# A change to a kernel

A Trainium2 kernel in Tile. Each change is traced through the code before it is run; then its result is given, and at the end why.

## The reference

~~~python
import jax
import jax.numpy as jnp
from jax import lax
import numpy as np
D_MODEL = 1024
BATCH = 1
SEQ = 512
DEPTH = 2
CHUNK = 64
N_META = 16
N_HEADS_A = 8
HEAD_DIM = 64
D_A = N_HEADS_A * HEAD_DIM
N_IDX_HEADS = 8
IDX_DIM = HEAD_DIM
TOPK_MAX = 256
POOL_WINDOWS = (2, 4, 8, 16)
N_POOL_GROUPS = len(POOL_WINDOWS)
D_B = D_MODEL // 2
POOL_GROUP_DIM = D_B // N_POOL_GROUPS
Q_BLOCK = 128
ROPE_THETA = 10000.0
EPS = 1e-6
NEG_INF = -1e30
IN_WIDTHS = (D_A, HEAD_DIM, HEAD_DIM, D_A, D_B, D_B, N_IDX_HEADS * IDX_DIM, IDX_DIM, N_IDX_HEADS, 2 * D_MODEL)
D_IN = sum(IN_WIDTHS)
kernel_name = 'hybrid_dsa_pool_gated_block'
def rms_norm(x, g):
    xf = x.astype(jnp.float32)
    y = xf * lax.rsqrt(jnp.mean(xf * xf, axis=-1, keepdims=True) + EPS)
    return (y * g.astype(jnp.float32)).astype(x.dtype)
def rope_tables(length, dim):
    inv_freq = 1.0 / (ROPE_THETA ** (jnp.arange(0, dim, 2, dtype=jnp.float32) / dim))
    ang = jnp.arange(length, dtype=jnp.float32)[:, None] * inv_freq[None, :]
    ang = jnp.concatenate([ang, ang], axis=-1)
    return jnp.cos(ang), jnp.sin(ang)
def apply_rope(x, cos, sin):
    half = x.shape[-1] // 2
    xf = x.astype(jnp.float32)
    rot = jnp.concatenate([-xf[..., half:], xf[..., :half]], axis=-1)
    return (xf * cos + rot * sin).astype(x.dtype)
def chunk_id(pos):
    return jnp.where(pos < N_META, 0, 1 + (pos - N_META) // CHUNK)
def indexer_sparse_attention(q, k, v, q_idx, k_idx, w_idx, k_top):
    B, T = q.shape[0], q.shape[1]
    n_blk = -(-T // Q_BLOCK)
    t_pad = n_blk * Q_BLOCK
    def to_blocks(a):
        a = jnp.pad(a, [(0, 0), (0, t_pad - T)] + [(0, 0)] * (a.ndim - 2))
        return jnp.moveaxis(a.reshape((B, n_blk, Q_BLOCK) + a.shape[2:]), 1, 0)
    key_chunk = chunk_id(jnp.arange(T))
    query_chunk = chunk_id(jnp.arange(t_pad)).reshape(n_blk, Q_BLOCK)
    k_idx_f = k_idx.astype(jnp.float32)
    idx_scale = (N_IDX_HEADS ** -0.5) * (IDX_DIM ** -0.5)
    attn_scale = HEAD_DIM ** -0.5
    gather = jax.vmap(lambda table, ids: table[ids])
    def one_block(args):
        qb, qib, wib, qcb = args
        s = jnp.einsum('bqhd,bkd->bqhk', qib.astype(jnp.float32), k_idx_f)
        score = jnp.einsum('bqhk,bqh->bqk', jax.nn.relu(s), wib.astype(jnp.float32) * idx_scale)
        visible = key_chunk[None, :] <= qcb[:, None]
        score = jnp.where(visible[None], score, NEG_INF)
        _, sel = lax.top_k(score, k_top)
        valid = key_chunk[sel] <= qcb[None, :, None]
        kg = gather(k, sel)
        vg = gather(v, sel)
        logits = jnp.einsum('bqhd,bqkd->bqhk', qb, kg).astype(jnp.float32) * attn_scale
        logits = jnp.where(valid[:, :, None, :], logits, NEG_INF)
        p = jax.nn.softmax(logits, axis=-1).astype(vg.dtype)
        return jnp.einsum('bqhk,bqkd->bqhd', p, vg)
    out = lax.map(one_block, (to_blocks(q), to_blocks(q_idx), to_blocks(w_idx), query_chunk))
    return jnp.moveaxis(out, 0, 1).reshape(B, t_pad, N_HEADS_A, HEAD_DIM)[:, :T]
def multiscale_pool(u, pool_w, pool_b, pool_s):
    B, T, C = u.shape
    G = POOL_GROUP_DIM
    uf = u.astype(jnp.float32)
    cs = jnp.concatenate([jnp.zeros((B, 1, C), jnp.float32), jnp.cumsum(uf, axis=1)], axis=1)
    t1 = jnp.arange(1, T + 1, dtype=jnp.float32)
    means = []
    for g, w in enumerate(POOL_WINDOWS):
        csg = cs[..., g * G:(g + 1) * G]
        lag = jnp.concatenate([jnp.zeros((B, w, G), jnp.float32), csg[:, :T + 1 - w]], axis=1)
        cnt = jnp.minimum(t1, float(w))
        means.append((csg[:, 1:] - lag[:, 1:]) / cnt[None, :, None])
    pooled = (jnp.concatenate(means, axis=-1) - uf).astype(u.dtype).reshape(B, T, N_POOL_GROUPS, G)
    mixed = jnp.einsum('btgc,gcd->btgd', pooled, pool_w) + pool_b.reshape(N_POOL_GROUPS, G)
    return mixed.reshape(B, T, C) * pool_s
def hybrid_layer(x, norm_g, w_in, qn_g, kn_g, pool_w, pool_b, pool_s, w_a, w_b, w_out, cos, sin, k_top):
    B, T, _ = x.shape
    h = rms_norm(x, norm_g)
    proj = jnp.einsum('btd,de->bte', h, w_in)
    q, k, v, gate_a, u_b, gate_b, q_idx, k_idx, w_idx, merge = jnp.split(
        proj, np.cumsum(IN_WIDTHS)[:-1].tolist(), axis=-1)
    cos_h, sin_h = cos[:, None, :], sin[:, None, :]
    q = apply_rope(rms_norm(q.reshape(B, T, N_HEADS_A, HEAD_DIM), qn_g), cos_h, sin_h)
    k = apply_rope(rms_norm(k, kn_g), cos, sin)
    q_idx = apply_rope(q_idx.reshape(B, T, N_IDX_HEADS, IDX_DIM), cos_h, sin_h)
    k_idx = apply_rope(k_idx, cos, sin)
    attn = indexer_sparse_attention(q, k, v, q_idx, k_idx, w_idx, k_top).reshape(B, T, D_A)
    y_a = jnp.einsum('bte,ed->btd', attn * jax.nn.silu(gate_a), w_a)
    pooled = multiscale_pool(u_b, pool_w, pool_b, pool_s)
    y_b = jnp.einsum('bte,ed->btd', pooled * jax.nn.silu(gate_b), w_b)
    g_a, g_b = jnp.split(jax.nn.sigmoid(merge), 2, axis=-1)
    return x + jnp.einsum('btd,de->bte', g_a * y_a + g_b * y_b, w_out)
def setup_inputs(seed: int = 0) -> dict:
    key = jax.random.key(seed)
    ks = jax.random.split(key, 12)
    def nrm(k, shape, scale):
        return scale * jax.random.normal(k, shape, jnp.float32)
    return {
        'x': nrm(ks[0], (BATCH, SEQ, D_MODEL), 1.0),
        'meta_tokens': nrm(ks[1], (N_META, D_MODEL), 1.0),
        'norm_gain': 1.0 + nrm(ks[2], (DEPTH, D_MODEL), 0.05),
        'w_in': nrm(ks[3], (DEPTH, D_MODEL, D_IN), D_MODEL ** -0.5),
        'q_norm_gain': 1.0 + nrm(ks[4], (DEPTH, HEAD_DIM), 0.05),
        'k_norm_gain': 1.0 + nrm(ks[5], (DEPTH, HEAD_DIM), 0.05),
        'pool_w': nrm(ks[6], (DEPTH, N_POOL_GROUPS, POOL_GROUP_DIM, POOL_GROUP_DIM), POOL_GROUP_DIM ** -0.5),
        'pool_b': nrm(ks[7], (DEPTH, D_B), 0.02),
        'pool_scale': 1.0 + nrm(ks[8], (DEPTH, D_B), 0.1),
        'w_branch_a': nrm(ks[9], (DEPTH, D_A, D_MODEL), D_A ** -0.5),
        'w_branch_b': nrm(ks[10], (DEPTH, D_B, D_MODEL), D_B ** -0.5),
        'w_out': nrm(ks[11], (DEPTH, D_MODEL, D_MODEL), D_MODEL ** -0.5),
    }
def reference(x, meta_tokens, norm_gain, w_in, q_norm_gain, k_norm_gain, pool_w, pool_b, pool_scale,
              w_branch_a, w_branch_b, w_out):
    B, S, _ = x.shape
    k_top = min(TOPK_MAX, S // 4)
    meta = jnp.broadcast_to(meta_tokens.astype(x.dtype)[None], (B, N_META, D_MODEL))
    h = jnp.concatenate([meta, x], axis=1)
    T = S + N_META
    cos, sin = rope_tables(T, HEAD_DIM)
    for l in range(DEPTH):
        h = hybrid_layer(h, norm_gain[l], w_in[l], q_norm_gain[l], k_norm_gain[l], pool_w[l], pool_b[l],
                         pool_scale[l], w_branch_a[l], w_branch_b[l], w_out[l], cos, sin, k_top)
    return h[:, N_META:]
_drawn_inputs = setup_inputs
def setup_inputs(seed=0):
    import zlib
    import numpy as np
    out = dict(_drawn_inputs(seed))
    spreads = {}
    factors = {'q_norm_gain': 8.0, 'k_norm_gain': 8.0, 'pool_b': 6.016}
    for name, (base, spread) in spreads.items():
        noise = np.random.default_rng([zlib.crc32(name.encode()), seed]).standard_normal(out[name].shape)
        drawn = base * np.exp(spread * noise) if base else spread * noise
        out[name] = jnp.asarray(drawn.astype(out[name].dtype))
    for name, factor in factors.items():
        out[name] = (out[name] * factor).astype(out[name].dtype)
    return out
~~~

## The kernel

This version passes the check below. Parts that the changes do not touch are left out, as marked.

~~~python
from collections import deque
from contextlib import ExitStack, nullcontext
import concourse.bass as bass
import concourse.tile as tile
from concourse import mybir
from concourse._compat import with_exitstack
F32 = mybir.dt.float32
F32R = mybir.dt.float32r
AF = mybir.ActivationFunctionType
OP = mybir.AluOpType
AX = mybir.AxisListType
D = 1024
KT = D // 128
T = 528
# ... lines 15 to 22 left out
HB = 272
NCOL = 968
LB = 6
# ... lines 26 to 38 left out
LEAD = 5
# ... lines 40 to 42 left out
class Metered:
    def __init__(self, engine, cost):
        self.engine, self.cost, self.us = engine, cost, 0.0
    def __getattr__(self, name):
        fn = getattr(self.engine, name)
        def call(*a, **k):
            self.us += self.cost(name, *a)
            return fn(*a, **k)
        return call
def cols(ap):
# ... lines 53 to 56 left out
def pe_cost(name, out, a, b):
    if name == "transpose":
        return 0.082 if a.dtype == F32R else 0.107
    n = cols(b)
# ... lines 61 to 63 left out
def dve_cost(name, out, a=None, *rest):
    if name == "memset":
        return 0.1
    n = max(cols(out), cols(a))
    return 0.15 + n * (0.00052 if name in ("tensor_copy", "tensor_scalar") else 0.00104)
@with_exitstack
def tile_block(ctx: ExitStack, tc: tile.TileContext, x, meta, w_in, pool_w, w_a, w_b, w_out, rows, hgain, c_tab, out):
    nc = tc.nc
    act, gp = nc.scalar, nc.gpsimd
    pe, dve = Metered(nc.tensor, pe_cost), Metered(nc.vector, dve_cost)
    one = ctx.enter_context(tc.tile_pool(name="one", bufs=1))
    wpool = ctx.enter_context(tc.tile_pool(name="wpool", bufs=2))
    tmp = ctx.enter_context(tc.tile_pool(name="tmp", bufs=2))
    psum = ctx.enter_context(tc.tile_pool(name="psum", bufs=4, space=bass.MemoryType.PSUM))
    ctx.enter_context(tc.manual_schedule(engines={mybir.EngineType.PE, mybir.EngineType.DVE}))
    def f(ap):
        return ap.bitcast(F32)
# ... lines 81 to 83 left out
    def w_rows(w, c0, cols):
        return w.rearrange("(k p) e -> p k e", p=128)[:, :, c0:c0 + cols]
    chunks = []
    mixed, by_dma = set(), set()
    for l in range(2):
        wi = w_rows(w_in[l], 0, w_in.shape[2])
        chunks.append([(wi[:, :, 512:640], 0), (wi[:, :, 2688:2816], 128)])
# ... lines 91 to 97 left out
        chunks += [[(w_rows(w_a[l], c, 512), 0)] for c in (0, 512)]
        chunks += [[(w_rows(w_out[l], c, 256), 0)] for c in (0, 256, 512, 768)]
    W = {"load": 0, "prep": 0, "use": 0}
    raws, ready = {}, {}
    def w_load():
        c = W["load"]
        if c >= len(chunks):
            return
        W["load"] += 1
        kt = chunks[c][0][0].shape[1]
# ... lines 108 to 114 stand in the diff
    prep_q = deque()
    hold = [10 ** 6]
    popped = [0]
    progress = {}
    def prep_one():
        popped[0] += 1
        prep_q.popleft()()
    def w_tile():
        return wpool.tile([128, 1024], F32R, tag="w", name="w", bufs=8)
    def w_prep_enqueue(eng=dve):
        c = W["prep"]
        if c >= len(chunks):
            return
        W["prep"] += 1
        kt = chunks[c][0][0].shape[1]
        cols = 2048 // kt
        ready[c] = {}
        if c in mixed:
            prep_q.extend(mixed_prep(c))
            return
        parts = ready[c] = ([], [])
        def split(which):
            t = w_tile().rearrange("p (k e) -> p k e", e=cols)
            parts[which].extend(t[:, k] for k in range(kt // 2))
            return t
        his = {}
        def high(s):
            his[s] = split(0)
            act.copy(his[s], raws[c][s])
        def low(s):
            eng.tensor_sub(split(1), raws[c][s], f(his[s]))
            if s == 1:
                del raws[c]
                w_load()
        def second():
            low(0)
            high(1)
        def minus(s):
            t = split(1)
            act.activation(t, raws[c][s], AF.Copy, scale=-1.0)
            gp.dma_start(t, raws[c][s], accum_op=OP.add)
        def plus(s):
            t = split(0)
            act.copy(t, raws[c][s])
            if s == 1:
                del raws[c]
                w_load()
        if c in by_dma:
            prep_q.extend((lambda: minus(0), lambda: minus(1), lambda: plus(0), lambda: plus(1)))
        else:
            prep_q.extend((lambda: high(0), second, lambda: low(1)))
# ... lines 166 to 172 stand in the diff
            ops[n] = t
# ... lines 174 to 207 stand in the diff
            def item():
# ... lines 209 to 217 stand in the diff
    def chunk(ahead=True):
        flush_prep()
        c = W["use"]
        W["use"] += 1
        if ahead:
            w_prep_enqueue()
        return ready.pop(c)
    pend = deque()
    fill = deque()
    count = [0]
    rate = [1]
    def later(fn, n=2):
        pend.append((count[0] + n, fn))
    def pump(n=1):
        for _ in range(n):
            while fill:
# ... lines 234 to 236 left out
                except StopIteration:
                    fill.popleft()
    credit = [0.0]
    sel = deque()
# ... lines 241 to 246 left out
    def group_done():
# ... lines 248 to 253 left out
        if prep_q and hold[0]:
            hold[0] -= 1
# ... lines 256 to 260 left out
        while spare[0] > 0 and sel:
# ... lines 262 to 264 left out
            except StopIteration:
                sel.popleft()
            spare[0] -= dve.us - before
        seen[1] = dve.us
    def flush():
        while pend:
            pend.popleft()[1]()
    def drain():
        while fill:
# ... lines 274 to 277 left out
    act.activation(warm, ones, AF.Exp)
    idle = tmp.tile([128, 544], F32R, tag="L", name="idle", bufs=LB)
    gp.memset(f(idle), 0.0)
    gp.tensor_copy(idle[:, :512], f(idle[:, :512]))
    def spin(n):
        ps = bank("d")
        for _ in range(n):
            pe.matmul(ps[:, :512], idle[:, :128], idle[:, :512], start=True, stop=True)
    spin(W0)
    consts = one.tile([128, NCOL], F32, name="consts")
# ... lines 288 to 294 stand in the diff
    dma(par, rows)
    dma(xt[:, 0, :], x[0, 0:128, :])
    dma(xt[:, 1, :], x[0, 128:256, :])
    w_load()
    for t in range(2, 4):
        dma(xt[:, t, :], x[0, t * 128:(t + 1) * 128, :])
    dma(consts[:, 128:], c_tab[:, 128:])
    dma(gains, bass.AP(tensor=hgain.tensor, offset=hgain.offset, ap=[[0, 128], [128, 2], [64, 2], [1, 64]]))
    w_load()
    ident = consts[:, 0:128]
# ... lines 305 to 310 left out
    act.copy(identr, ident)
    mhalf = one.tile([128, 1], F32, name="mhalf")
    dve.memset(mhalf, -0.5)
    parT = one.tile([128, 32], F32, name="parT")
    psc = one.tile([128, 8], F32, name="psc")
    RES = [one.tile([128, KT, T], F32, tag="R", name="res")]
    dram = ctx.enter_context(tc.tile_pool(name="dram", bufs=1, space=bass.MemoryType.DRAM))
    KK = one.tile([128, 2, T], F32R, name="KK")
# ... lines 319 to 328 left out
    def small(n, name):
        return tmp.tile([128, n], F32, tag=f"sm{n}", name=name, bufs=6)
    def sheet(n, name):
        if n > HB:
            return tmp.tile([128, 544], F32, tag="L", name=name, bufs=LB)
        return tmp.tile([128, HB], F32, tag="tt", name=name, bufs=6)
    def tables(l):
        gk = tmp.tile([128, 64], F32, tag="gk", name="gk", bufs=1)
        gp.tensor_scalar(gk, gains[:, 1, l], -0.125, None, op0=OP.mult)
        gq = gains[:, 0, l]
        def bc(g):
            return g[:, None, :].to_broadcast([128, 5, 64])
        def sw(g):
            return g.rearrange("p (a d) -> p a d", a=2)[:, None, ::-1, :].to_broadcast([128, 5, 2, 32])
        s4 = stab.rearrange("p t (a d) -> p t a d", a=2)
        for tab, g, w in ((Ck, gk, Sk), (Cq, gq, Sq)):
            gp.tensor_tensor(tab, ctab, bc(g), op=OP.mult)
            gp.tensor_tensor(w.rearrange("p t (a d) -> p t a d", a=2), s4, sw(g), op=OP.mult)
    def inv_rms(o, i, eng=gp):
        half = mhalf[:o.shape[0], :1].to_broadcast(list(o.shape))
        if i is not None:
            eng.tensor_scalar(o, i, EPS, None, op0=OP.add)
        gp.tensor_tensor(o, o, half, op=OP.pow)
# ... lines 352 to 374 stand in the diff
        ps = bank("d")
        for h in H:
            for k in range(KT):
                pe.matmul(ps[:m, :e], h[:, k, s:s + m], w[0][k][:, :e], start=k == 0 and h is hhi, stop=False)
                if h is hlo and k == 3:
                    half_done()
        for k in range(KT):
            pe.matmul(ps[:m, :e], hhi[:, k, s:s + m], w[1][k][:, :e], start=False, stop=k == KT - 1)
        return ps
    def tok_trio(w, mid):
        hi, lo = H
        pss = [bank("v"), bank("d"), bank("d")]
        first, last_ = range(KT // 2), range(KT // 2, KT)
        for a, b, ks in ((hi, w[0], first), (lo, w[0], first), (hi, w[0], last_), (lo, w[0], last_),
                         (hi, w[1], range(KT))):
            if a is hi and ks is last_:
                mid()
            for k in ks:
                for t in range(3):
                    s, m = TOK[t]
                    pe.matmul(pss[t][:m, :KV], a[:, k, s:s + m], b[k][:, :KV], start=a is hi and b is w[0] and k == 0,
                              stop=b is w[1] and k == KT - 1)
        return pss
    def dense(w, mt_, a, n, rhs=H, kt=KT, late=False):
        ps = bank("d")
        c = slice(mt_ * 128, (mt_ + 1) * 128)
        steps = [(w[0], r, k) for k in range(kt) for r in rhs] + [(w[1], rhs[0], k) for k in range(kt)]
        if late:
            steps.sort(key=lambda e: e[1] is rhs[1])
        parts = max(n * kt // 1024, 1)
# ... lines 405 to 411 left out
    def kv_post(l, t, ps):
        s, m = TOK[t]
        p2 = ps[:m, :256].rearrange("p (g c) -> p g c", g=2)[:, :, 0:64]
        sq = tmp.tile([128, 64], F32, tag="tt", name="sq", bufs=6)
        ss = small(1, "ss")
        act.activation(sq[:m], ps[:m, 0:64], AF.Square, scale=HD ** -0.5, accum_out=ss[:m])
        rk = small(1, "rk")
        inv_rms(rk[:m], ss[:m])
        t1 = tmp.tile([128, HB], F32, tag="tt", name="t1", bufs=6)
        t2 = tmp.tile([128, HB], F32, tag="tt", name="t2", bufs=6)
        v1 = t1[:m, :128].rearrange("p (g d) -> p g d", g=2)
# ... lines 423 to 427 left out
        if t:
            act.activation(V[:, t - 1, :], ps[:, 64:128], AF.Copy, scale=0.5)
            act.activation(wab[:, t - 1], ps[:, 192:200], AF.Abs, scale=IDX_SCALE)
            act.activation(wsg[:, t - 1], ps[:, 192:200], AF.Sign, scale=-1.0 if t == 1 else 1.0)
        else:
            act.activation(VM, ps[:m, 64:128], AF.Copy, scale=0.5)
# ... lines 434 to 438 left out
            later(meta_values, 3)
        gp.tensor_tensor(t1[:m, :128], t1[:m, :128], t2[:m, :128], op=OP.add)
        ks = tmp.tile([128, 4, 128], F32R, tag="P", name="ks", bufs=3)
        k4 = ks[:m].rearrange("p (g a) (b d) -> p g a b d", g=2, b=2)
        b1 = v1[:, :, None, :].to_broadcast([m, 2, 2, 64])
# ... lines 444 to 458 left out
    def q_post(t, ps, normed, dst):
        s, m = TOK[t]
        p3 = ps[:m, :256].rearrange("p (h d) -> p h d", h=4)
        t1 = tmp.tile([128, HB], F32, tag="tt", name="t1", bufs=6)
        t2 = tmp.tile([128, HB], F32, tag="tt", name="t2", bufs=6)
        v1 = t1[:m, :256].rearrange("p (h d) -> p h d", h=4)
        C, S = (Cq[:m, t], Sq[:m, t]) if normed else (ctab[:m, t], stab[:m, t])
# ... lines 466 to 477 left out
            qs = tmp.tile([128, 544], F32R, tag="L", name="qs", bufs=LB)[:, :512].rearrange("p (h c) -> p h c", h=4)
# ... lines 479 to 495 left out
    def index_steps(i, g, qS):
        n = NK[i]
        for hh in range(4):
            h = 4 * g + hh
            r = tmp.tile([128, 544], F32, tag="L", name="r", bufs=LB)
            for o, w in KPARTS[i]:
# ... lines 502 to 505 left out
                act.activation(r[:, n - 1::-1] if i == 0 else r[:, o:o + e], ps[:, :e], AF.Relu,
                               scale=wab[:, i, h:h + 1])
# ... lines 508 to 539 left out
    QS = {}
    SIL = {}
    split_q = []
    def attention(ensure):
# ... lines 544 to 558 left out
        def soft(u):
# ... lines 560 to 562 left out
            L = {}
            for hh, pi, o, w, ps in st[u]:
                if pi == 0:
                    L[hh] = tmp.tile([128, 544], F32, tag="L", name="lt", bufs=LB)
# ... lines 567 to 574 left out
        def scale(u):
            i, j = divmod(u, 4)
            n = NK[i]
            L, sm = st[u]
# ... lines 579 to 584 left out
        def turn(u):
            i = u // 4
            L = st[u]
# ... lines 588 to 599 left out
        def values(u):
# ... lines 601 to 603 left out
            for bs, pt in st.pop(u):
# ... lines 605 to 608 left out
        def meta_turn(i):
            tp = bank("a")
            pe.transpose(tp[:, :128], pms[i].rearrange("p h c -> p (h c)"), ident)
            pt = tmp.tile([128, 128], F32, tag="ptm", name="ptm", bufs=1)
            act.copy(pt, tp[:, :128])
# ... lines 614 to 618 left out
        def gated(i):
            s = TOK[i + 1][0]
            dst = SIL["a"][:, :, s:s + 128]
            dve.tensor_tensor(dst, pvs[i].rearrange("p (a c) -> p a c", a=4), dst, op=OP.mult)
            split_q.append((s, 128))
        for u in range(-1, 17):
            if u + 1 < 16:
                logits(u + 1)
            if 0 <= u < 16:
                scale(u)
# ... lines 629 to 643 left out
    def meta_attn(qm):
# ... lines 645 to 650 left out
        lt = tmp.tile([128, 544], F32, tag="L", name="lt", bufs=LB)
        dve.tensor_reduce(mn, ps[:, :16], axis=AX.X, op=OP.min)
        act.activation(lt[:, :16], ps[:, :16], AF.Exp, scale=-1.0, bias=mn, accum_out=sm)
# ... lines 654 to 659 left out
        pe.transpose(tp[:16, :128], lt[:, :16], ident)
        pt = tmp.tile([128, 4, 2, 16], F32, tag="P", name="pt", bufs=3)
        act.copy(pt[:16], tp[:16, :128].rearrange("p (a b c) -> p a b c", a=4, b=2))
        yield
        pv = bank("v")
        for p in range(2):
            pe.matmul(pv[64 * p:64 * p + 64, :64], VM, pt[:16, :, p, :], start=True, stop=True)
        yield
        dst = SIL["a"][:, :, 0:16]
# ... lines 669 to 728 stand in the diff
            ops = ready[c]
            w_prep_enqueue()
            bs = [bank("d") for _ in range(3)]
            U, S, X = (bs[r] for r in ROLES[q % 3])
            done = [0]
            def product(ps, name, start):
                while progress[c] <= NEEDS[name]:
                    prep_one()
                B, wt = operands[name], ops[name]
                for k in range(4):
                    for e, (x, y) in enumerate(((0, 0), (0, 1), (1, 0))):
                        pe.matmul(ps[:, :n2], wt[:, x, k], B(y, k), start=start and k == e == 0,
                                  stop=k == 3 and e == 2, skip_group_check=True)
# ... lines 742 to 748 stand in the diff
                cs = slice(s0 + t * n2, s0 + (t + 1) * n2)
                if q < 4:
                    th = src if in_sheet else sheet(n2, "th")[:, :n2]
                    act.activation(th, src, AF.Tanh, scale=0.5)
# ... lines 753 to 759 stand in the diff
                gate(eh, t, o, True)
            def out(ps, name):
                o = sheet(n2, name)[:, :n2]
                act.copy(o, ps[:, :n2])
# ... lines 764 to 770 stand in the diff
            product(X, "a12", True)
            end()
            product(U, "s2", False)
            u = out(U, "u2")
            total(0, 0, X, p1)
            end()
            product(S, "s1", True)
            p5 = out(S, "p5")
            end()
            product(U, "s3", False)
            total(1, 1, U, p5)
            end()
            product(S, "s4", False)
            if q == 7:
                alos()
            end()
            product(U, "a22", False)
            total(0, 1, S, u)
            gate(1, 0, U[:, :n2], False)
# ... lines 790 to 799 stand in the diff
        for t in ts_:
            s, m = TOK[t]
            src = mt if t == 0 else xt[:, t - 1, :]
            with tc.issue_after(after) if after else nullcontext():
                act.activation(junk[:m], src, AF.Square, scale=D ** -0.5, accum_out=ss0[:m, t:t + 1])
        for c in (slice(0, 2), slice(2, 3)) if hf == 0 else (slice(3, 5),):
            inv_rms(rstd[:, c], ss0[:, c])
        for t in ts_:
            s, m = TOK[t]
            src = mt if t == 0 else xt[:, t - 1, :]
            kk = KT if t == 0 else 4
            for k0 in range(0, KT, kk):
                tp = bank("v" if t == 0 else "a")
                for k in range(kk):
                    c = (k0 + k) * 128
                    pe.transpose(tp[:, k * m:(k + 1) * m], src[:, c:c + 128], ident[:m, :m])
                (act.copy if (t, k0) == (2, 0) else dve.tensor_copy)(
                    RES[0][:, k0:k0 + kk, s:s + m], tp[:, :kk * m].rearrange("p (k c) -> p k c", k=kk))
    tp = bank("d")
    pe.transpose(tp[:, :32], par, ident[:32, :32])
    dve.tensor_copy(parT, tp[:, :32])
    dve.tensor_scalar(psc, parT[:, 24:32], 0.5, None, op0=OP.mult)
    x_half(0)
    w_prep_enqueue(gp)
    flush_prep()
    halved = norm_half(0, 0, rstd, LAG0, ())
    def second_x():
        x_half(1, halved)
        tables(0)
    hooks = {0: second_x, 1: lambda: norm_half(0, 1, rstd, LAG1)}
    for l in range(2):
        full = [(0, 0, HB, 0), (1, HB, T - HB, 0)]
        halves = full if l == 0 else [(1, 16, T - 16, 0)]
        wk = chunk()
# ... lines 834 to 840 stand in the diff
        pss = tok_trio(wk, hooks[0])
        flush_prep()
        w = chunk(ahead=False)
        for t in range(3):
            later(lambda t=t, ps=pss[t]: kv_post(l, t, ps), 1)
        group_done()
        hooks[1]()
        for what, t in (("q", 1), ("q", 2), ("k", 3), ("k", 4), ("q", 3), ("q", 4)):
            if what == "k":
                ps = tok_group(t, wk, KV)
                later(lambda t=t, ps=ps: kv_post(l, t, ps), 1)
            else:
                index_queries(t, 0, w)
            group_done()
# ... lines 855 to 863 stand in the diff
            w = chunk()
            for t in range(0 if l == 0 else 1, 5):
# ... lines 866 to 878 stand in the diff
            for mi in range(2):
                j = 2 * c + mi
                for hf, a, n, o in halves:
                    ps = dense(w, mi, a, n)
                    th = sheet(n, "th")
                    act.activation(th[:, :n], ps[:, :n], AF.Tanh, scale=0.5)
# ... lines 885 to 891 stand in the diff
        def finish(j, u, cur):
            dve.scalar_tensor_tensor(cur[:, 16:544], cur[:, 16:544], 1.0 / (2 << j), u[:, 16:544], op0=OP.mult,
                                     op1=OP.subtract)
        def mix(j, u, pj, l=l, pw=pw, sb=sb, mhi=mhi, mlo=mlo, halves=halves):
            b = parT[:, 16 + 4 * l + j:17 + 4 * l + j]
            s = psc[:, 4 * l + j:4 * l + j + 1]
            pss = []
            for hf, a, n, o in halves:
                ps = bank("a")
                pe.matmul(ps[:, :n], pw[:, j, :], pj[:, 16 + a:16 + a + n], start=True, stop=True)
                pss.append(ps)
            def second():
                for (hf, a, n, o), ps in zip(halves, pss):
                    d = sb[:, j, a:a + n]
                    dve.scalar_tensor_tensor(d, ps[:, :n], b, d, op0=OP.add, op1=OP.mult)
                    act.activation(mhi[:, j, a:a + n], d, AF.Copy, scale=s)
            def third():
                for hf, a, n, o in halves:
                    dve.scalar_tensor_tensor(mlo[:, j, a:a + n], sb[:, j, a:a + n], s, f(mhi[:, j, a:a + n]),
                                             op0=OP.mult, op1=OP.subtract)
            later(second, 1)
            later(third, 2)
        drain()
        for c in (1, 0):
            w = chunk()
            for mi in (1, 0):
                j = 2 * c + mi
                u = tmp.tile([128, 544], F32, tag="L", name="u", bufs=LB)
                gp.memset(u[:, 0:16], 0.0)
                for hf, a, n, o in full:
                    ps = dense(w, mi, a, n)
                    act.copy(u[:, 16 + a:16 + a + n], ps[:, :n])
                    group_done()
                cur, other = u, None
                for e in range(j + 1):
                    d = 1 << e
                    lo_ = 2 * d - 1
                    nxt = other if other is not None else tmp.tile([128, 544], F32, tag="L", name="us", bufs=LB)
                    gp.tensor_tensor(nxt[:, lo_:544], cur[:, lo_:544], cur[:, lo_ - d:544 - d], op=OP.add)
                    other = cur if cur is not u else None
                    cur = nxt
                gp.tensor_tensor(cur[:, 16:32], cur[:, 16:32], rect[:, j, :], op=OP.mult)
                later(lambda j=j, u=u, cur=cur: finish(j, u, cur), UF + j // 2)
                later(lambda j=j, u=u, cur=cur: mix(j, u, cur), UF + 1 + j // 2)
        zb = one.tile([128, KT, T], F32, tag="C", name="zb")
        ta = {}
        queries(0)
        sa = one.tile([128, 4, T], F32, tag="D", name="sila")
        SIL["a"] = sa
        for c in range(2):
            w = chunk()
            for mi in range(2):
                j = 2 * c + mi
                for hf, a, n, o in halves:
                    ps = dense(w, mi, a, n)
                    th = sheet(n, "th")
                    act.activation(th[:, :n], ps[:, :n], AF.Tanh, scale=0.5)
                    later(lambda th=th, ps=ps, j=j, a=a, n=n: dve.scalar_tensor_tensor(
                        sa[:, j, a:a + n], th[:, :n], 1.0, ps[:, :n], op0=OP.add, op1=OP.mult), 1)
                    group_done()
        queries(1)
        def attend():
            def ensure(i):
                while len(sel) > (1 if i < 2 else 0):
                    try:
                        next(sel[0])
                    except StopIteration:
                        sel.popleft()
            yield from attention(ensure)
            if l == 0:
# ... lines 962 to 982 stand in the diff
        alo_q = []
        def splits():
            while split_q:
                a, n = split_q.pop(0)
                act.copy(ahi[:, :, a:a + n], sa[:, :, a:a + n])
                alo_q.append((a, n))
        def alos():
# ... lines 990 to 1002 stand in the diff
                j = 4 * c + mi
                for hf, a, n, o in (halves if l == 0 else [(0, 16, HB - 16, 0), (1, HB, T - HB, 0)]):
                    ps = dense(w, mi, a, n, (ahi, alo), 4, True)
                    d = ta[j][:, a:a + n]
                    dve.scalar_tensor_tensor(d, d, 1.0, ps[:, :n], op0=OP.add, op1=OP.mult)
                    dve.tensor_add(d, d, zb[:, j, a:a + n])
                    act.copy(hhi[:, j, a:a + n], d)
                    gp.tensor_sub(hlo[:, j, a:a + n], d, f(hhi[:, j, a:a + n]))
                    if hf:
                        group_done()
                if c == 0:
                    if mi == 0:
                        RES[0] = one.tile([128, KT, T], F32, tag="R", name="res")
                    for k in (2 * mi, 2 * mi + 1):
                        dma(RES[0][:, k, :], kept[:, k, :])
        if l == 0:
            sq = tmp.tile([128, 544], F32, tag="L", name="sqs", bufs=LB)
            mm = one.tile([128, 5], F32, name="msq")
            dve.memset(mm, 1.0)
            def out_group(w, mi, j, halves):
                for hf, a, n, o in halves:
                    ps = dense(w, mi, a, n)
                    d = RES[0][:, j, a:a + n]
                    dve.scalar_tensor_tensor(d, ps[:, :n], 0.5, d, op0=OP.mult, op1=OP.add)
                    if j == 0:
                        act.activation(sq[:, a:a + n], d, AF.Square, scale=D ** -0.5)
                    elif j < KT - 1:
                        t = tmp.tile([128, HB], F32, tag="tt", name="tq", bufs=6)
                        act.activation(t[:, :n], d, AF.Square, scale=D ** -0.5)
                        gp.tensor_tensor(sq[:, a:a + n], sq[:, a:a + n], t[:, :n], op=OP.add)
                    else:
                        t = last[hf] = tmp.tile([128, HB], F32, tag="tt", name="tl", bufs=6)
                        act.activation(t[:, :n], d, AF.Square, scale=D ** -0.5)
                    group_done()
            last = {}
            def stats(hf):
                sp = bank("a")
                for t in ((0, 1, 2) if hf == 0 else (3, 4)):
                    s, m = TOK[t]
                    o = s - hf * HB
                    pe.matmul(sp[:m, t:t + 1], sq[:, s:s + m], ones, start=True, stop=False)
                    pe.matmul(sp[:m, t:t + 1], last[hf][:, o:o + m], ones, start=False, stop=True)
                c = slice(0, 3) if hf == 0 else slice(3, 5)
                for m, cc in ((16, slice(0, 1)), (128, slice(1, 3))) if hf == 0 else ((128, c),):
                    dve.tensor_scalar(mm[:m, cc], sp[:m, cc], EPS, None, op0=OP.add)
                inv_rms(mm[:, c], None)
            for c in range(2):
                w = chunk()
                for mi in range(2):
                    out_group(w, mi, 2 * c + mi, halves)
# ... lines 1053 to 1055 left out
            for hs in (halves[:1], halves[1:]):
                for c, w in ((2, w2), (3, w3)):
                    for mi in range(2):
                        out_group(w, mi, 2 * c + mi, hs)
                    if c == 2 and hs[0][0] == 1:
                        w_prep_enqueue()
                if hs[0][0] == 0:
                    later(lambda: stats(0), 1)
                    later(lambda: norm_half(1, 0, mm, LAG2), 2)
            hooks = {0: lambda: stats(1), 1: lambda: norm_half(1, 1, mm, LAG3)}
        else:
            for c in range(4):
                w = chunk()
                for t in range(1, 5):
                    s, m = TOK[t]
                    hf = 0 if t <= 2 else 1
# ... lines 1072 to 1087 left out
_OUT = (1, 512, 1024)
# ... lines 1089 to 1111 left out
def kernel(**inputs):
# ... lines 1113 to 1121 left out
    for name, a in given:
        arrays[f"in_{name}_dram"] = a
        args.append(nc.dram_tensor(f"in_{name}_dram", a.shape, mybir.dt.from_np(a.dtype), kind="ExternalInput").ap())
    args.append(nc.dram_tensor("out_0_dram", _OUT, F32, kind="ExternalOutput").ap())
# ... lines 1126 to 1129 left out
~~~

## The check

Each version is built for the chip and then run in the instruction-level simulator with its race detector on. The run must end, and the outputs must be finite and agree with the reference within bounds. A version can fail by a data race, a semaphore race, a deadlock, NaN or inf, wrong values, a read of memory that it has not written, or a refusal by the build. The simulator fills memory that was never written with NaN and refuses most reads of bytes that still belong to an earlier tile. Tile gives a tile its slot at its first write; tiles of one tag take their slots in the order in which the code first writes them, while other ready work may be reordered; a deadlock over slots is found when the kernel is built.

## Change 1, to the kernel above

~~~diff
--- before.py
+++ after.py
@@ -108,7 +108,7 @@
         cols = 2048 // kt
         raws[c] = []
         for s in range(2):
-            r = wpool.tile([128, kt // 2, cols], F32, tag="raw", name="raw", bufs=3)
+            r = wpool.tile([128, kt // 2, cols], F32, tag="raw", name="raw", bufs=4)
             for src, o in chunks[c]:
                 nc.sync.dma_start(r[:, :, o:o + src.shape[2]], src[:, s * kt // 2:(s + 1) * kt // 2, :])
             raws[c].append(r)
@@ -166,7 +166,7 @@
     def mixed_prep(c):
         r0, r1 = raws[c]
         blk = {"a11": r0[:, :, 0:128], "a21": r0[:, :, 128:256], "a12": r1[:, :, 0:128], "a22": r1[:, :, 128:256]}
-        src = {"a11": "a11", "a12": "a12", "a22": "a22", "s3": "a11", "s2": "a11", "s1": "a21", "s4": "a12"}
+        src = {"a11": "a11", "a12": "a12", "a22": "a22", "s3": "a11", "s2": "s2", "s1": "a21", "s4": "a12"}
         ops = ready[c]
         def hi(n):
             t = w_tile().rearrange("p (s k e) -> p s k e", s=2, k=4)
@@ -174,34 +174,37 @@
             act.copy(t[:, 0], blk[src[n]])
         def lo(n):
             dve.tensor_sub(ops[n][:, 1], blk[src[n]], f(ops[n][:, 0]))
-        def mix(eng, n, x, y, op):
-            eng.tensor_tensor(blk[src[n]], blk[src[x]], blk[src[y]], op=op)
+        def mix(eng, to, x, y, op):
+            eng.tensor_tensor(blk[to], blk[x], blk[y], op=op)
         def i0():
             hi("a11")
         def i1():
             lo("a11")
-            mix(gp, "s3", "a11", "a21b", OP.subtract)
+            mix(gp, "a11", "a11", "a21", OP.subtract)
+            hi("a12")
         def i2():
+            lo("a12")
+            blk["s2"] = tmp.tile([128, 544], F32, tag="L", name="s2", bufs=LB)[:, :512].rearrange(
+                "p (k e) -> p k e", k=4)
+            mix(dve, "s2", "a22", "a11", OP.subtract)
+            mix(gp, "a21", "a21", "a22", OP.add)
+        def i3():
+            hi("s2")
+        def i4():
+            lo("s2")
+            mix(dve, "a12", "a12", "s2", OP.subtract)
+            hi("s1")
+        def i5():
+            lo("s1")
             hi("s3")
-            hi("a12")
-            mix(gp, "s1", "a21b", "a22", OP.add)
-        def i3():
+        def i6():
             lo("s3")
-            lo("a12")
-            mix(dve, "s2", "a22", "s3", OP.subtract)
-            hi("s1")
-        def i4():
-            lo("s1")
-            hi("s2")
-        def i5():
-            lo("s2")
-            mix(dve, "s4", "a12", "s2", OP.subtract)
-            hi("a22")
-        def i6():
-            lo("a22")
             hi("s4")
         def i7():
             lo("s4")
+            hi("a22")
+        def i8():
+            lo("a22")
             del raws[c]
             w_load()
         def counted(fn):
@@ -209,9 +212,8 @@
                 fn()
                 progress[c] += 1
             return item
-        src["a21b"] = "a21"
         progress[c] = 0
-        return [counted(fn) for fn in (i0, i1, i2, i3, i4, i5, i6, i7)]
+        return [counted(fn) for fn in (i0, i1, i2, i3, i4, i5, i6, i7, i8)]
     def flush_prep():
         while prep_q:
             prep_one()
@@ -288,7 +290,8 @@
     par = one.tile([32, 128], F32, name="par")
     gains = one.tile([128, 2, 2, 64], F32, name="gains")
     xt = one.tile([128, 4, D], F32, tag="C", name="xt")
-    mt = one.tile([16, D], F32, tag="Alo", name="mt")
+    start = one.tile([128, 2, D], F32, tag="D", name="start")
+    junk, mt = start[:, 0, :], start[:16, 1, :]
     dma = nc.sync.dma_start
     dma(consts[:, :128], c_tab[:, :128])
     dma(mt, meta)
@@ -352,23 +355,25 @@
     hhi = one.tile([128, KT, T], F32R, name="hhi")
     hlo = one.tile([128, KT, T], F32R, name="hlo")
     H = hhi, hlo
+    NF = [None]
     def norm_half(l, hf, rstd, lag=1, pool=(1, 3, 5, 7)):
         a, n = (0, HB) if hf == 0 else (HB, T - HB)
         rb = bank("a")
         for t in ((0, 1, 2) if hf == 0 else (3, 4)):
             s, m = TOK[t]
             pe.transpose(rb[:, s - a:s - a + m], rstd[:m, t:t + 1].to_broadcast([m, 128]), ident[:m, :m])
-        ts_ = {}
+        if hf == 0:
+            NF[0] = [one.tile([128, 4, T], F32, tag=tag, name="nf") for tag in ("Ahi", "Alo")]
+        nf = [NF[0][k // 4][:, k % 4, a:a + n] for k in range(KT)]
         for k in range(KT + lag):
             if k < KT:
-                t = ts_[k] = tmp.tile([128, 544], F32, tag="L", name="t", bufs=LB)
-                dve.scalar_tensor_tensor(t[:, :n], RES[0][:, k, a:a + n], parT[:, l * 8 + k:l * 8 + k + 1], rb[:, :n],
+                t = nf[k]
+                dve.scalar_tensor_tensor(t, RES[0][:, k, a:a + n], parT[:, l * 8 + k:l * 8 + k + 1], rb[:, :n],
                                          op0=OP.mult, op1=OP.mult)
-                end = act.copy(hhi[:, k, a:a + n], t[:, :n])
+                end = act.copy(hhi[:, k, a:a + n], t)
             if k >= lag:
                 j = k - lag
-                t = ts_.pop(j)
-                (gp if j in pool else dve).tensor_sub(hlo[:, j, a:a + n], t[:, :n], f(hhi[:, j, a:a + n]))
+                (gp if j in pool else dve).tensor_sub(hlo[:, j, a:a + n], nf[j], f(hhi[:, j, a:a + n]))
         return end.ins
     def tok_group(t, w, e=256):
         s, m = TOK[t]
@@ -669,60 +674,65 @@
         dve.tensor_tensor(dst, pv[:, :64].rearrange("p (a c) -> p a c", a=4), dst, op=OP.mult)
         split_q.append((0, 16))
         yield
-    def sums_of_h(s0, n2):
+    def sums_of_h(l, s0, n2):
         ts_ = one.tile([128, 2, 2, 4, T // 2], F32R, tag="R", name="hsum")
-        t1_ = one.tile([128, 2, 4, T // 2], F32R, tag="Alo", name="hsum1")
-        x1 = [tmp.tile([128, 2, n2], F32, tag="B", name="x1", bufs=9) for _ in range(2)]
-        full = slice(s0, s0 + 2 * n2)
         c0, c1 = slice(s0, s0 + n2), slice(s0 + n2, s0 + 2 * n2)
-        ab, xs = {}, {}
-        def whole(i):
-            for k in (i, i + 4):
-                t = ab[k] = tmp.tile([128, 544], F32, tag="L", name="hsheet", bufs=LB)
-                gp.tensor_tensor(t[:, :2 * n2], f(hhi[:, k, full]), f(hlo[:, k, full]), op=OP.add)
-        def dest(n, i, s):
-            if n == 4:
-                return H[s][:, i, c1]
-            return ts_[:, n - 2, s, i, :n2]
-        def sums(i):
-            a, b = ab.pop(i), ab.pop(i + 4)
-            a0, a1, b0, b1 = a[:, :n2], a[:, n2:2 * n2], b[:, :n2], b[:, n2:2 * n2]
-            t1 = x1[i // 2][:, i % 2]
-            t = {n: sheet(n2, f"x{n}")[:, :n2] for n in (3, 2, 4)}
-            dve.tensor_tensor(t1, a1, a0, op=OP.subtract)
-            dve.tensor_tensor(t[3], b1, a1, op=OP.subtract)
-            dve.tensor_tensor(t[2], b1, t1, op=OP.subtract)
-            dve.tensor_tensor(t[4], b0, t[2], op=OP.subtract)
-            for n in (3, 2, 4):
-                act.copy(dest(n, i, 0), t[n])
-            xs[i] = t
-        def lows(i):
-            for n, t in xs.pop(i).items():
-                dve.tensor_sub(dest(n, i, 1), t, f(dest(n, i, 0)))
+        far = dram.tile([128, 2, 2, 2, n2], F32, name=f"far{l}")
+        nf = NF[0]
+        t1_ = []
+        def sums(g):
+            k = slice(2 * g, 2 * g + 2)
+            a0, a1, b0, b1 = nf[0][:, k, c0], nf[0][:, k, c1], nf[1][:, k, c0], nf[1][:, k, c1]
+            dve.tensor_tensor(a0, a1, a0, op=OP.subtract)
+            dve.tensor_tensor(a1, b1, a1, op=OP.subtract)
+            dve.tensor_tensor(b1, b1, a0, op=OP.subtract)
+            dma(far[:, 0, g], a0)
+            act.copy(ts_[:, 1, 0, k, :n2], a1)
+            act.copy(ts_[:, 0, 0, k, :n2], b1)
+        def lows(g):
+            k = slice(2 * g, 2 * g + 2)
+            a1, b0, b1 = nf[0][:, k, c1], nf[1][:, k, c0], nf[1][:, k, c1]
+            dve.tensor_tensor(b0, b0, b1, op=OP.subtract)
+            dma(far[:, 1, g], b0)
+            dve.tensor_sub(ts_[:, 1, 1, k, :n2], a1, f(ts_[:, 1, 0, k, :n2]))
+            dve.tensor_sub(ts_[:, 0, 1, k, :n2], b1, f(ts_[:, 0, 0, k, :n2]))
+        back = {}
+        def fetch(w, g):
+            t = back[w, g] = tmp.tile([128, 544], F32, tag="L", name="hsheet", bufs=LB)[:, :2 * n2].rearrange(
+                "p (k c) -> p k c", k=2)
+            dma(t, far[:, w, g])
+        def high(w, g):
+            if w == 0 and not t1_:
+                t1_.append(one.tile([128, 2, 4, T // 2], F32R, tag="Alo", name="hsum1"))
+            k = slice(2 * g, 2 * g + 2)
+            act.copy(H[0][:, k, c1] if w else t1_[0][:, 0, k, :n2], back[w, g])
+        def low(w, g):
+            k = slice(2 * g, 2 * g + 2)
+            hi, lo = [H[s][:, k, c1] if w else t1_[0][:, s, k, :n2] for s in range(2)]
+            dve.tensor_sub(lo, back.pop((w, g)), f(hi))
+        early = deque([lambda: sums(0), lambda: lows(0), lambda: sums(1), lambda: lows(1)])
+        late = deque([lambda: fetch(1, 0), lambda: fetch(1, 1), lambda: high(1, 0), lambda: low(1, 0),
+                      lambda: high(1, 1), lambda: low(1, 1), lambda: fetch(0, 0), lambda: fetch(0, 1)])
         def last_sum():
             for g in range(2):
-                act.copy(t1_[:, 0, 2 * g:2 * g + 2, :n2], x1[g])
+                high(0, g)
             for g in range(2):
-                dve.tensor_sub(t1_[:, 1, 2 * g:2 * g + 2, :n2], x1[g], f(t1_[:, 0, 2 * g:2 * g + 2, :n2]))
-        plan = {16: ((1, 5, 8, 12), (4, 8, 11, 15), (5, 9, 12, 16)), 8: ((1, 3, 4, 6), (2, 4, 6, 7), (3, 5, 7, 8))}
-        def step(n, slots):
-            for fn, when in zip((lows, sums, whole), plan[slots][::-1]):
-                if n in when:
-                    fn(when.index(n))
+                low(0, g)
         operands = {
             "a11": lambda s, k: H[s][:, k, c0],
             "a12": lambda s, k: H[s][:, 4 + k, c0],
             "s4": lambda s, k: H[s][:, 4 + k, c1],
-            "s1": lambda s, k: t1_[:, s, k, :n2],
+            "s1": lambda s, k: t1_[0][:, s, k, :n2],
             "s2": lambda s, k: ts_[:, 0, s, k, :n2],
             "s3": lambda s, k: ts_[:, 1, s, k, :n2],
             "a22": lambda s, k: H[s][:, k, c1],
         }
-        return step, last_sum, operands
+        return early, late, last_sum, operands
     ROLES = [(0, 1, 2), (2, 0, 1), (1, 2, 0)]
-    NEEDS = {"a11": 1, "a12": 3, "s2": 5, "s1": 4, "s3": 3, "s4": 7, "a22": 6}
+    NEEDS = {"a11": 1, "a12": 2, "s2": 4, "s1": 5, "s3": 6, "s4": 7, "a22": 8}
     def mix_gates(zb, ta, s0, n2, operands, splits, alos):
-        base = popped[0]
+        base = popped[0] - progress[W["use"]]
+        end_ = [None]
         for q in range(8):
             c = W["use"]
             W["use"] += 1
@@ -742,7 +752,7 @@
             def end():
                 done[0] += 1
                 group_done()
-                if popped[0] < base + 8 * q + done[0] + LEAD and prep_q:
+                while prep_q and popped[0] < base + 9 * q + LEAD + done[0] * 9 // 7:
                     prep_one()
             def gate(eh, t, src, in_sheet):
                 j = 2 * q + eh
@@ -753,7 +763,7 @@
                     d = zb[:, j, cs]
                     later(lambda: dve.scalar_tensor_tensor(d, th, 1.0, d, op0=OP.add, op1=OP.mult), 2)
                 else:
-                    act.activation(ta[j - KT][:, cs], src, AF.Tanh, scale=0.5)
+                    end_[0] = act.activation(ta[j - KT][:, cs], src, AF.Tanh, scale=0.5).ins
             def total(eh, t, ps, part):
                 o = sheet(n2, "c")[:, :n2]
                 dve.tensor_tensor(o, ps[:, :n2], part, op=OP.add)
@@ -764,7 +774,7 @@
                 return o
             if q >= 4:
                 for j in (2 * q - KT, 2 * q + 1 - KT):
-                    ta[j] = tmp.tile([128, T], F32, tag="B", name="ta", bufs=9)
+                    ta[j] = tmp.tile([128, T], F32, tag="B", name="ta", bufs=8)
             product(U, "a11", True)
             p1 = out(U, "p1")
             end()
@@ -790,10 +800,10 @@
             end()
             splits()
             ready.pop(c)
+        return end_[0]
     ss0 = one.tile([128, 5], F32, name="ss0")
     rstd = one.tile([128, 5], F32, name="rstd0")
     dve.memset(ss0, 1.0)
-    junk = one.tile([128, D], F32, tag="Ahi", name="junk")
     def x_half(hf, after=None):
         a, n = (0, HB) if hf == 0 else (HB, T - HB)
         ts_ = (0, 1, 2) if hf == 0 else (3, 4)
@@ -834,7 +844,7 @@
         KI[0] = one.tile([128, 2, T], F32R, tag="C", name="KI")
         rate[0] = R_IDX
         def index_queries(t, g, w):
-            qi = tmp.tile([128, 4, 128], F32R, tag="B", name="qi", bufs=9)
+            qi = tmp.tile([128, 4, 128], F32R, tag="B", name="qi", bufs=8)
             ps = tok_group(t, w)
             later(lambda: q_post(t, ps, False, qi), 1)
             later(lambda: fill.append(index_steps(t - 1, g, qi)), FI)
@@ -855,9 +865,14 @@
             if (what, t) == ("k", 4):
                 w_prep_enqueue()
         w = chunk()
+        kept = dram.tile([128, KT, T], F32, name=f"kept{l}")
         for t in range(1, 5):
             index_queries(t, 1, w)
+            for k in (2 * t - 2, 2 * t - 1):
+                dma(kept[:, k, :], RES[0][:, k, :])
             group_done()
+        s0, n2 = (0, T // 2) if l == 0 else (16, (T - 16) // 2)
+        early, late, last_sum, operands = sums_of_h(l, s0, n2)
         if l == 0:
             qm = one.tile([128, NH, 16], F32R, name="qm")
         def queries(g):
@@ -866,13 +881,10 @@
                 if t == 0:
                     dst = qm[:, 4 * g:4 * g + 4, :]
                 else:
-                    dst = QS[t - 1, g] = tmp.tile([128, 4, 128], F32R, tag="B", name="qq", bufs=9)
+                    dst = QS[t - 1, g] = tmp.tile([128, 4, 128], F32R, tag="B", name="qq", bufs=8)
                 ps = tok_group(t, w)
                 later(lambda t=t, ps=ps, dst=dst: q_post(t, ps, True, dst), 1)
                 group_done()
-        kept = dram.tile([128, KT, T], F32, name=f"kept{l}")
-        for k in range(KT):
-            later(lambda k=k, kept=kept, r=RES[0]: dma(kept[:, k, :], r[:, k, :]), 1 + k)
         sb = one.tile([128, 4, T], F32, tag="D", name="silb")
         for c in range(2):
             w = chunk()
@@ -885,7 +897,9 @@
                     later(lambda th=th, ps=ps, j=j, a=a, n=n: dve.scalar_tensor_tensor(
                         sb[:, j, a:a + n], th[:, :n], 1.0, ps[:, :n], op0=OP.add, op1=OP.mult), 1)
                     group_done()
-        pw = one.tile([128, 4, 128], F32, tag="pw", name="pw")
+                    if j and early:
+                        early.popleft()()
+        pw = tmp.tile([128, 4, 128], F32, tag="B", name="pw", bufs=8)
         nc.sync.dma_start(pw, pool_w[l].rearrange("g c d -> c g d"))
         mhi = one.tile([128, 4, T], F32R, tag="Ahi", name="mhi")
         mlo = one.tile([128, 4, T], F32R, tag="Alo", name="mlo")
@@ -962,21 +976,19 @@
                 yield from meta_attn(qm)
         fill.append(attend())
         rate[0] = R_ATT[l]
-        s0, n2 = (0, T // 2) if l == 0 else (16, (T - 16) // 2)
-        sums, last_sum, operands = sums_of_h(s0, n2)
         for c in range(2):
             w = chunk()
             if c == 1:
-                hold[0] = 4
+                hold[0] = 5
             for mi in range(4):
                 j = 4 * c + mi
                 for hf, a, n, o in halves:
                     ps = dense(w, mi, a, n, (mhi, mlo), 4)
                     act.copy(zb[:, j, a:a + n], ps[:, :n])
-                    sums((c * 4 + mi) * len(halves) + (hf if l == 0 else 0), 8 * len(halves))
+                    if late and (l == 1 or hf):
+                        late.popleft()()
                     group_done() if hf else half_done()
         hold[0] = 10 ** 6
-        sums(8 * len(halves), 8 * len(halves))
         last_sum()
         ahi = one.tile([128, 4, T], F32R, tag="Ahi", name="ahi")
         alo = one.tile([128, 4, T], F32R, tag="Alo", name="alo")
@@ -990,13 +1002,14 @@
             while alo_q:
                 a, n = alo_q.pop(0)
                 dve.tensor_sub(alo[:, :, a:a + n], sa[:, :, a:a + n], f(ahi[:, :, a:a + n]))
-        mix_gates(zb, ta, s0, n2, operands, splits, alos)
+        gates_end = mix_gates(zb, ta, s0, n2, operands, splits, alos)
         drain()
         splits()
         alos()
         flush()
         if l == 0:
-            tables(1)
+            with tc.issue_after(gates_end):
+                tables(1)
         for c in range(2):
             w = chunk()
             for mi in range(4):
~~~

### Trace

1. Hunks in order.
- `raw` goes from 3 to 4 buffers (4096 bytes each).
- `mixed_prep` mixes in place in `a11`, `a21` and `a12`, takes an `L` sheet for `s2`, and has nine items.
- `junk` and `mt` become slices of `start`, tag `D`.
- `norm_half` keeps its fp32 result in `nf` (tags `Ahi`, `Alo`) instead of `L` sheets.
- `sums_of_h` now works in place in `nf`, stores two sums in the DRAM tile `far`, writes `ts_` (tag `R`), and returns the deques `early` and `late`.
- `NEEDS`, `base` and the pacing in `end` change. `gates_end` is returned.
- Tag `B` goes to 8 buffers, and `pw` moves into it.
- The `kept` stores move up. `early` is popped in the silb loop, `late` in the zb loop.
- `tables(1)` is placed under `issue_after`.

2. Space. `raw` adds 4096 bytes. `B` loses one slot of 528·4 = 2112, and the old `pw` tag loses 2048. The sum is −64. `start` is 2·1024·4 = 8192, within tag `D`'s 4·528·4 = 8448. `nf` is 8448, the size of `mhi`. Nothing grows.

3. Does `mixed_prep` overwrite a block too soon?
- i1 runs `lo("a11")` before `mix(gp, "a11", "a11", "a21")`.
- i2 runs `lo("a12")`, then forms s2 = a22 − (a11−a21), then a21 := a21+a22, after a21's old value was used in i1.
- i4 runs `lo("s2")`, then a12 := a12 − s2.
- `hi("s1")` reads `a21`, `hi("s3")` reads `a11`, and `hi("s4")` reads `a12`. All three come after their mixes.
These are the old formulas.

4. Does `NEEDS` match the items? `lo` runs in i1 (a11), i2 (a12), i4 (s2), i5 (s1), i6 (s3), i7 (s4) and i8 (a22). The table says 1, 2, 4, 5, 6, 7, 8, and the loop is `while progress[c] <= NEEDS[name]`. The `hi` order a11, a12, s2, s1, s3, s4, a22 equals the `product` order, so the `w` slots free in the order in which they are taken.

5. `norm_half`: `nf` has 8 blocks of `n` columns, and half 1 reuses `NF[0]` from half 0. The first `Ahi`/`Alo` tiles are now `nf`. In layer 1 they follow `ahi`/`alo`, whose last readers are the `w_a` products, which come earlier in code. `lag` only delays the `tensor_sub`, which reads `nf[j]` before `sums` alters it in code order. That overlap is one that Tile tracks.

6. `start`: `mt` is `start[:16, 1, :]`, written by `dma(mt, meta)`. `junk` is `start[:, 0, :]`, written by the Square activation. They are disjoint, and `sb` takes tag `D` after `x_half(1)`.

7. Tag `R`: `ts_` is first written in `sums(0)`, after the eight `kept` stores: t = 1 gives k = 0, 1 and t = 4 gives k = 6, 7. All blocks are stored before the slot changes hands.

8. Algebra of the sums. a0 := a1−a0 (s1), a1 := b1−a1 (s3), b1 := b1−a0 (s2), and in `lows` b0 := b0−b1 (the old `t[4]`, operand `a22`). `far[:, 0]` holds s1 and `far[:, 1]` holds the fourth sum. This agrees with the old formulas provided that all four `early` items run.

9. Do all four run? `early` is `sums(0), lows(0), sums(1), lows(1)`. The only pop is `if j and early: early.popleft()()`, inside `for hf, a, n, o in halves`.
- Layer 0: `halves = full` has two entries. j = 0 pops nothing. j = 1 gives two pops, `sums(0)` and `lows(0)`. j = 2 gives `sums(1)` and `lows(1)`. At j = 3 the deque is empty. Four ran.
- Layer 1: `halves` is `[(1, 16, T - 16, 0)]`, one entry. j = 0 pops nothing, j = 1 pops `sums(0)`, j = 2 pops `lows(0)`, and j = 3 pops `sums(1)`. Three ran, and `lows(1)` stays queued.

10. Is the remainder popped later? Between this loop and the zb loop stand `pw`, `mhi`, `mlo`, `finish`, `mix`, `drain`, the u loop, `zb`, `ta`, `queries`, `sa` with its own loop, and `attend`. None names `early`. The left-out lines are unchanged code from a version that had no such deque. The next call of `sums_of_h` would only rebind the name, and layer 1 is the last. So `lows(1)` never runs in layer 1.

11. What does it leave unwritten in layer 1, with n2 = 256?
- `far[:, 1, 1]`: its only writer is `dma(far[:, 1, g], b0)` with g = 1. The tile is named `far1`, distinct from `far0`.
- `ts_[:, 1, 1, 2:4, :n2]` and `ts_[:, 0, 1, 2:4, :n2]`, the low parts of s3 and s2.

12. Are they read? `late` has eight items. Layer 1 pops once for each of eight (c, mi): `if late and (l == 1 or hf)`. The second pop is `fetch(1, 1)`, which runs `dma(t, far[:, 1, 1])` on bytes that nothing wrote. `high(1, 1)` then copies that sheet into `H[0][:, 2:4, c1]`, operand `a22`. Later `product(U, "s2", False)` reads `ts_[:, 0, 1, k]` for k = 2, 3, which were never written in this tile and hold the earlier `res` tile's bytes. No schedule changes either fact.

13. Remaining places.
- Tag `L`: the fetched sheets (0,0) and (0,1) live until `last_sum`, beside `s2` of the next chunk (under `hold[0] = 5` the four groups run i0 to i3) and the attention sheets. Six slots serve them. How many sheets attention holds at once is in left-out lines, so no cycle can be shown.
- Tag `B`: at most eight query tiles, then eight `ta`, with `pw` read by `mix` early on. The attention pacing is partly unseen here too.
- `issue_after(gates_end)`: `gates_end` is a ScalarE activation and `tables` issues GpSimd work, so the edge adds nothing. It is set, since q ≥ 4 always reaches the `else`.
- Tag `Alo`: `t1_` is first written in `last_sum`, after the last `mlo` product.
- The GpSimd mix of `a21` is followed by ScalarE reads under semaphores that Tile makes.

14. Weighing. Step 9 is certain on every schedule: layer 1 has three pops for four items. It is met first when `fetch(1, 1)` reads `far1` bytes never written, and again when the s2 and s3 products read the unwritten part of `hsum`. NaN fill makes NaN the visible follow-on. A slot deadlock found by the build would come earlier, but the printed lines show none. The forecast is a read of memory that was never written.

Verdict before the run: it reads memory that it has not written, or goes out of bounds (chance of passing: 4 in 100).

### Result

The version produced NaN or inf.

~~~text
NonfiniteError: far1_6226 has 65536 nan elements, 100%
~~~

## Trying a fix

Steps 9 to 12 found this fault: in layer 1 `lows(1)` never runs. The 65536 NaN elements of `far1` are 128·2·256, exactly the block `far[:, 1, 1]` that `fetch(1, 1)` reads, hence 100%. The repair must supply a fourth pop; `j == 0` has an unused slot.

~~~diff
--- before.py
+++ after.py
@@ -898,5 +898,5 @@
                         sb[:, j, a:a + n], th[:, :n], 1.0, ps[:, :n], op0=OP.add, op1=OP.mult), 1)
                     group_done()
-                    if j and early:
+                    if (j or l == 1) and early:
                         early.popleft()()
         pw = tmp.tile([128, 4, 128], F32, tag="B", name="pw", bufs=8)
~~~

Layer 1 now pops at j = 0, 1, 2, 3, so `lows(1)` writes `far[:, 1, 1]` and both low parts of `ts_` before `mhi` and `mlo` take the `nf` slots. Layer 0 keeps its four pops, and `late` has eight in both layers. `sums(0)` still follows `norm_half` and the `kept` stores. No tile or byte is added, and the build already accepted the slots. A later numerical or race fault hidden by the NaN is the remaining risk. Chance of passing: 88 in 100.

The patched version passed the check.

The pass confirms that the missing fourth pop was the fault and that no second one lay behind it in the simulator; the patched version was not run on a chip. The patch cures the fault and keeps the whole change. In layer 1 the three items that already ran each come one group earlier, and `lows(1)` runs in the last group; layer 0 is untouched. Emptying `early` after the silb loop, before `mhi` is written, would do as well.

## Why change 1 failed

The rule comes from the code: every item of `early` must run before `late` fetches what it stores, before a product reads its part of `ts_`, and before `mhi` and `mlo` take the slots of the `nf` tiles that it reads. Before the change, `plan` held a separate set of slots for 16 and for 8 groups, and a closing `sums(8 * len(halves), 8 * len(halves))` ran the last `lows`.

By the code a chip would be harmed too (not run): undefined bytes would feed the layer 1 gates; whether its result would be NaN or finite is not settled.

The trace in hindsight. The cause was reached, though the verdict named the event as a read of never-written memory while the result reports it as NaN; step 14 called NaN the visible follow-on. Steps 9 to 12 decided the case and hold. Step 13 left the `L` and `B` slot demand open because attention lines are left out; the build got through, so no slot deadlock was found there. The unwritten `ts_` low parts named in step 11 have the same cause, and the patched version does not have them.

To carry over. When inline work becomes a queue popped inside a loop, count the pops for every layer against the queue's length, above all where one layer's loop has fewer halves. Check that each item runs before the first reader of what it writes, and before a later tile takes the slot of a tile that it reads.
